# A change to a kernel

A Trainium2 kernel in Tile. Each change is traced through the code before it is run; then its result is given, and at the end why.

## The inputs

From the reference program:

~~~python
D_MODEL = 1024
BATCH = 1
SEQ = 2048
DEPTH = 1
GRID_W = 64
NA_W = D_MODEL // 2
NA_HEAD_DIM = 64
NA_HEADS = NA_W // NA_HEAD_DIM
NA_KH = 8
NA_KW = 16
ML_W = D_MODEL // 2
ML_HEADS = 4
ML_HEAD_DIM = ML_W // ML_HEADS
MIX_W = NA_W + ML_W
ML_CHUNK = 64
CONV_W = 5
EPS = 1e-6
IN_SPLITS = (NA_W,) * 4 + (ML_W,) * 5 + (ML_HEADS,) * 4
IN_W = 4 * NA_W + 5 * ML_W + 4 * ML_HEADS
kernel_name = 'hybrid_natten2d_bimlstm_block'
_drawn_inputs = setup_inputs
def setup_inputs(seed: int = 0) -> dict:
    key = jax.random.key(seed)
    ks = jax.random.split(key, 14)
    D = D_MODEL
    x = jax.random.normal(ks[0], (BATCH, SEQ, D), jnp.float32)
    c = jax.random.normal(ks[1], (BATCH, D), jnp.float32)
    w_ada = jax.random.normal(ks[2], (DEPTH, D, 3 * D), jnp.float32) * (0.5 * D ** -0.5)
    b_ada = jax.random.normal(ks[3], (DEPTH, 3 * D), jnp.float32) * 0.02
    norm_w = 1.0 + 0.1 * jax.random.normal(ks[4], (DEPTH, D), jnp.float32)
    w_in = jax.random.normal(ks[5], (DEPTH, D, IN_W), jnp.float32) * (D ** -0.5)
    n_main = 4 * NA_W + 5 * ML_W
    fgate_base = jnp.linspace(3.0, 6.0, ML_HEADS, dtype=jnp.float32)
    gk = jax.random.split(ks[6], 5)
    b_in = jnp.concatenate([
        0.02 * jax.random.normal(gk[0], (DEPTH, n_main), jnp.float32),
        0.1 * jax.random.normal(gk[1], (DEPTH, ML_HEADS), jnp.float32),
        fgate_base + 0.1 * jax.random.normal(gk[2], (DEPTH, ML_HEADS), jnp.float32),
        0.1 * jax.random.normal(gk[3], (DEPTH, ML_HEADS), jnp.float32),
        fgate_base + 0.1 * jax.random.normal(gk[4], (DEPTH, ML_HEADS), jnp.float32),
    ], axis=-1)
    conv_w = jax.random.normal(ks[7], (DEPTH, CONV_W, 2 * ML_W), jnp.float32) * (CONV_W ** -0.5)
    conv_b = 0.02 * jax.random.normal(ks[8], (DEPTH, 2 * ML_W), jnp.float32)
    rpb = 0.1 * jax.random.normal(ks[9], (DEPTH, NA_HEADS, 2 * NA_KH - 1, 2 * NA_KW - 1), jnp.float32)
    ml_norm_w = 1.0 + 0.1 * jax.random.normal(ks[10], (DEPTH, ML_W), jnp.float32)
    w_out = jax.random.normal(ks[11], (DEPTH, MIX_W, D), jnp.float32) * (MIX_W ** -0.5)
    final_norm_w = 1.0 + 0.1 * jax.random.normal(ks[12], (D,), jnp.float32)
    return {'x': x, 'c': c, 'w_ada': w_ada, 'b_ada': b_ada, 'norm_w': norm_w, 'w_in': w_in,
            'b_in': b_in, 'conv_w': conv_w, 'conv_b': conv_b, 'rpb': rpb, 'ml_norm_w': ml_norm_w,
            'w_out': w_out, 'final_norm_w': final_norm_w}
def setup_inputs(seed=0):
    import zlib
    import numpy as np
    out = dict(_drawn_inputs(seed))
    spreads = {}
    factors = {'b_ada': 3.871, 'norm_w': 2.874, 'conv_b': 49.926, 'rpb': 8.0, 'ml_norm_w': 3.844}
    for name, (base, spread) in spreads.items():
        noise = np.random.default_rng([zlib.crc32(name.encode()), seed]).standard_normal(out[name].shape)
        drawn = base * np.exp(spread * noise) if base else spread * noise
        out[name] = __import__('jax').numpy.asarray(drawn.astype(out[name].dtype))
    for name, factor in factors.items():
        out[name] = (out[name] * factor).astype(out[name].dtype)
    return out
~~~

## The kernel

This version passes the check below. Parts that the changes do not touch are left out, as marked.

~~~python
import itertools
from contextlib import ExitStack
import concourse.bass as bass
import concourse.tile as tile
from concourse import mybir
from concourse.masks import make_identity
F32 = mybir.dt.float32
F32R = mybir.dt.float32r
AF = mybir.ActivationFunctionType
ALU = mybir.AluOpType
PSUM = bass.MemoryType.PSUM
DRAM = bass.MemoryType.DRAM
P = 128
D = 1024
T = 2048
KT = D // P
NG = 4
GT = 512
GRID_W = 64
# ... lines 20 to 35 left out
PR_NR = [11, 15, 15, 12]
PR_T = [0, 1, 1, 2]
PC_C0 = [0, 8, 24, 40]
PC_NK = [24, 32, 32, 24]
# ... lines 40 to 47 left out
class Kernel:
    def __init__(self, tc, x, cT, w_ada, b_ada, norm_w, w_main, w_gate, b_col, b_row, b_gate, conv_w, conv_b,
# ... lines 50 to 52 left out
        self.w_main, self.w_gate, self.b_col, self.b_row = w_main, w_gate, b_col, b_row
# ... lines 54 to 57 left out
    def pool(self, stack, name, **kw):
        return stack.enter_context(self.tc.tile_pool(name=name, **kw))
    def defer(self, fn):
        self.deferred.append(fn)
# ... lines 62 to 73 left out
    def scratch(self):
# ... lines 75 to 78 left out
        self.d_zna = d.tile([16, P, 4, P], F32, name="d_zna")
        self.d_zml = d.tile([16, P, 4, P], F32, name="d_zml")
        self.d_qna = d.tile([2, 2, 16, P, 2, P], F32, name="d_qna")
        self.d_kna = d.tile([2, 512, T], F32, name="d_kna")
        self.d_mix = d.tile([16, P, 4, P], F32, name="d_mix")
        self.d_wo = d.tile([KT, P, D], F32, name="d_wo")
        self.d_fnw = d.tile([1, D], F32, name="d_fnw")
        self.d_gate = d.tile([1, D], F32, name="d_gate")
# ... lines 87 to 91 left out
    def constants(self):
# ... lines 93 to 103 left out
        self.gT = c.tile([P, KT], F32, name="gT")
        self.shT = c.tile([P, KT], F32, name="shT")
# ... lines 106 to 112 left out
    def phase1(self):
        nc, tc = self.nc, self.tc
        left = ExitStack()
        right = ExitStack()
        ht012 = self.pool(left, "ht012", bufs=1)
        self.hhi = [ht012.tile([P, KT, GT], F32R, name=f"hhi{g}") for g in range(3)]
        self.hlo = [ht012.tile([P, KT, GT], F32R, name=f"hlo{g}") for g in range(3)]
        self.gcols = self.pool(right, "gcols", bufs=1, side="right")
        wa = self.pool(right, "wa", bufs=1, side="right")
        self.raw = self.pool(right, "raw", bufs=1, side="right")
# ... lines 123 to 127 left out
        for nm, pl in (("a", wa), ("b", wb)):
            self.wslot.append(tuple(pl.tile([P, KT, 272 if nm == "a" else 256], F32R, name=f"w{part}_{nm}") for part in ("hi", "lo")))
# ... lines 130 to 136 left out
        self.pp = self.pool(ps1a, "pp", bufs=4, space=PSUM)
# ... lines 138 to 141 left out
        self.start(left)
# ... lines 143 to 151 left out
        self.phase1b(left, right)
# ... lines 153 to 155 left out
    def load_w(self, blk, slot, halves=(0, 1)):
        nc = self.nc
        hi, lo = self.wslot[slot]
        for half in halves:
            raw = self.raw.tile([P, 4, 256], F32, tag=f"raw{half}", name=f"raw_{blk}_{half}")
            nc.sync.dma_start(raw, self.w_main[blk, :, 4 * half : 4 * half + 4, :])
            ks = slice(4 * half, 4 * half + 4)
            nc.scalar.activation(hi[:, ks, :256], raw, AF.Copy)
            nc.gpsimd.tensor_tensor(lo[:, ks, :256], raw, hi[:, ks, :256].bitcast(F32), ALU.subtract)
    def start(self, left):
# ... lines 166 to 169 left out
        cact = ada.tile([P, KT], F32, name="cact")
        nc.sync.dma_start(cact, self.cT)
        nc.scalar.activation(cact, cact, AF.Silu)
        acc = ada.tile([P, 2 * D], F32, name="acc")
        bada = ada.tile([P, 24], F32, name="bada")
        nw = ada.tile([P, KT], F32, name="nw")
        xt = {}
        def load_x(tt):
            pool = early if tt // 4 == 2 else xp
            t = pool.tile([P, D], F32, tag="x", bufs=4, name=f"x_{tt}")
            nc.sync.dma_start(t, self.x[tt * P : (tt + 1) * P, :])
            xt[tt] = t
        def prep_x(tts):
# ... lines 183 to 185 left out
            for i, tt in enumerate(tts):
                junk = xp.tile([P, D], mybir.dt.bfloat16, tag="junk", bufs=1, name=f"junk_{tt}")
                nc.scalar.activation(junk, xt[tt], AF.Square, accum_out=ssq[:, i : i + 1])
            nc.vector.tensor_scalar(ssq, ssq, 1.0 / D, EPS, ALU.mult, ALU.add)
            self.rsqrt(xp, rst, ssq, f"x{tts[0]}", nc.gpsimd if tts[0] == 0 else None)
            for i, tt in enumerate(tts):
# ... lines 192 to 195 left out
        def ada_tile(part, q, kt):
            w = ada.tile([P, GT], F32, tag="wada", bufs=7, name=f"wada_{part}_{q}_{kt}")
            c0 = part * D + q * GT
            nc.sync.dma_start(w, self.w_ada[kt * P : (kt + 1) * P, c0 : c0 + GT])
            a = acc[:, c0 : c0 + GT]
# ... lines 201 to 219 left out
        def turned(k):
            tps[k] = self.tp.tile([P, GT], F32, tag="tp", name=f"tp_0_{k}")
            for tt in range(4):
                nc.tensor.transpose(tps[k][:, tt * P : (tt + 1) * P], xt[tt][:, k * P : (k + 1) * P], self.ident)
# ... lines 224 to 238 left out
        def make_h(tiles, k):
# ... lines 240 to 242 left out
            for j, tt in enumerate(tiles):
# ... lines 244 to 252 left out
        for kt in range(KT):
# ... lines 254 to 257 left out
        self.load_w(0, 0, (0,))
        rg = xp.tile([P, KT, 16], F32, name="rg")
# ... lines 260 to 263 left out
        for kt in range(KT):
            ada_tile(0, 0, kt)
        columns(1, 0)
        for k in range(3):
            turned(k)
        columns(0, 0)
        for kt in range(KT):
            ada_tile(1, 1, kt)
        self.load_w(0, 0, (1,))
        self.chain = iter(())
        first = self.vo_first(0)
        for k in range(4):
            first_h(k)
            if k == 0:
                turned(3)
        for k in range(4):
            if k:
                turned(k + 3)
# ... lines 282 to 284 left out
        for kt in range(KT):
            ada_tile(0, 1, kt)
            if kt >= 4:
                scaled(kt)
                if kt == 4:
                    turned(7)
# ... lines 291 to 294 left out
        for k in range(4, KT):
# ... lines 296 to 300 left out
        self.load_w(1, 1)
        self.small_loads()
        def next_h(tiles):
# ... lines 304 to 307 left out
            for k in range(0, KT, 2):
# ... lines 309 to 311 left out
        fills = self.table_fills()
        def fill(g):
            for _ in range(3 if g >= 2 else 0):
                next(fills, None)
        for g in range(NG):
# ... lines 317 to 326 left out
            if not nxt:
                self.load_w(2, 0)
# ... lines 329 to 331 left out
            if g == 1:
# ... lines 333 to 335 left out
                ht3 = self.pool(left, "ht3", bufs=1)
                self.hhi.append(ht3.tile([P, KT, GT], F32R, name="hhi3"))
                self.hlo.append(ht3.tile([P, KT, GT], F32R, name="hlo3"))
        for _ in fills:
            pass
        self.flush()
    def gate_row(self, pool):
        nc = self.nc
        cact = pool.tile([P, KT], F32, name="cact2")
        nc.sync.dma_start(cact, self.cT)
        nc.scalar.activation(cact, cact, AF.Silu)
        acc = pool.tile([P, D], F32, name="gsum")
        buf = [self.wide[:, :D], self.wide[:, D:]]
        def load(kt):
            nc.sync.dma_start(buf[kt % 2], self.w_ada[kt * P : (kt + 1) * P, 2 * D : 3 * D])
# ... lines 351 to 353 left out
        for kt in range(KT):
# ... lines 355 to 358 left out
            if kt + 2 < KT:
# ... lines 360 to 372 left out
    def mm3(self, ps, lhi, llo, rhi, rlo):
        nc = self.nc
        for k in range(KT):
            nc.tensor.matmul(ps, lhi(k), rhi(k), start=(k == 0), stop=False)
            nc.tensor.matmul(ps, lhi(k), rlo(k), start=False, stop=False)
            nc.tensor.matmul(ps, llo(k), rhi(k), start=False, stop=(k == KT - 1))
    def tok_tile(self, ps, slot, tt, width=256):
# ... lines 380 to 388 left out
    def ch_tile(self, ps, slot, sub, g, patch=False):
# ... lines 390 to 399 left out
    def nav_group(self, blk, slot, g):
        nc = self.nc
        c0 = (blk - 4) * 256
        st = self.stage_tile(f"stv_{blk}_{g}")
        for o in range(4):
            ps = self.pp.tile([P, GT], F32, tag="pp", name=f"pv_{blk}_{g}_{o}")
# ... lines 406 to 409 left out
        dst = self.d_vna[g * GT : (g + 1) * GT, c0 : c0 + 256].rearrange("(o p) c -> p o c", p=P)
# ... lines 411 to 413 left out
    def vo_first(self, g):
        hi, lo = self.wslot[0]
        self.firsts = [self.pp.tile([P, GT], F32, tag="pp", name=f"pvo_0_{4 * g + o}") for o in range(4)]
        for k in range(KT):
            for o, ps in enumerate(self.firsts):
                ts = slice(o * P, (o + 1) * P)
                a, b = self.hhi[g][:, k, ts], self.hlo[g][:, k, ts]
                for n, (m, w) in enumerate(((a, hi), (a, lo), (b, hi))):
                    self.nc.tensor.matmul(ps[:, :272], m, w[:, k, :], start=(k == 0 and n == 0), stop=(k == KT - 1 and n == 2))
            yield
    def vo_group(self, h, slot, g, first=None):
# ... lines 425 to 434 left out
                ps = self.pp.tile([P, GT], F32, tag="pp", name=f"pvo_{h}_{tt}")
# ... lines 436 to 455 left out
    def tables_columns(self, ct):
        nc = self.nc
        c0 = (0, 16, 48)[ct]
        k0 = (0, 8, 40)[ct]
        for i in range(16):
            c = c0 + i
# ... lines 462 to 488 left out
    def tok_blocks(self, chain_pool):
        self.wide = chain_pool.tile([P, 2 * D], F32, name="wide")
# ... lines 491 to 493 left out
        for n, blk in enumerate(order):
            self.load_w(blk + 1, (blk + 1) % 2)
# ... lines 496 to 507 left out
    def gate_chain(self, pool, gates):
        nc = self.nc
        rows_done = itertools.count()
        def new(name, shape=None):
# ... lines 512 to 515 left out
        def transposed(src, name):
            ps = self.sp.tile([P, GT], F32, tag="sp", name=f"ps_{name}")
            nc.tensor.transpose(ps[:, :P], src, self.ident)
            return ps[:, :P]
        gi, gf = new("gi"), new("gf")
# ... lines 521 to 524 left out
        i_r, f_r = new("i_r"), new("f_r")
# ... lines 526 to 528 left out
        a = new("absf")
# ... lines 530 to 532 left out
        lf = new("lf")
# ... lines 534 to 536 left out
        b, g, ml = new("b_r"), new("g_r"), new("ml_r")
# ... lines 538 to 546 left out
        ends = new("ends", (P, 2))
        for j, src in enumerate((b, ml)):
            nc.vector.tensor_copy(ends[fw, j : j + 1], src[fw, CH - 1 : CH])
            nc.vector.tensor_copy(ends[bw, j : j + 1], src[bw, 0:1])
# ... lines 551 to 554 left out
        line = lambda i, n: self.wide[0:1, i * CH : (i + n) * CH]
# ... lines 556 to 570 left out
        mlast = new("mlast", (1, 8, NC))
        nc.vector.tensor_sub(mlast, mnew, bl)
        dec = new("dec", (1, 8, NC))
# ... lines 574 to 584 left out
        mcol = new("mcol", (P, 2))
        nc.vector.tensor_copy(mcol, ps2[:, 0:2])
        nmlast = new("nmlast", (P, 1))
        nc.vector.tensor_scalar(nmlast, mcol[:, 1:2], -1.0, None, ALU.mult)
        yield
        m = new("m_r")
        nc.vector.tensor_scalar(m, ml, mcol[:, 0:1], None, ALU.max)
        mneg = new("mneg_r")
# ... lines 593 to 595 left out
        w_r, in_r, gu_r = new("w_r"), new("in_r"), new("gu_r")
# ... lines 597 to 602 left out
        for i, (name, src) in enumerate((("g", g), ("w", w_r), ("inter", in_r), ("guard", gu_r))):
            t = self.gtile[:, 1 + i].rearrange("p (d h c) -> p d h c", d=2, h=MH)
            nc.vector.tensor_copy(t.rearrange("p d h c -> p (d h c)"), transposed(src, f"c_{name}"))
            self.cols[name] = t
            yield
    def decays(self, pool, beside):
# ... lines 609 to 614 left out
        tiles = {}
        def load(n):
            h, gi = groups[n]
            flat = pool.tile([P, D], F32, tag=("wgate", "gacc")[n % 2], bufs=1, name=f"dec_{h}_{gi}")
            t = flat.rearrange("p (d c t) -> p d c t", d=2, c=4)
            for d in range(2):
                r = d * 64 + h * NC + 4 * gi
                src = self.d_mneg[r : r + 4].rearrange("r t -> (r t)").unsqueeze(0)
                nc.sync.dma_start(flat[:, d * 512 : (d + 1) * 512], src.broadcast_to([P, 512]))
# ... lines 624 to 627 left out
        for n, (h, gi) in enumerate(groups):
# ... lines 629 to 644 left out
    def gated_out(self, pool):
        nc = self.nc
        gate = pool.tile([P, D], F32, name="gate")
        nc.sync.dma_start(gate, self.d_gate.broadcast_to([P, D]))
        halves = [(k, slice(j * GT, (j + 1) * GT)) for k in range(KT) for j in range(2)]
# ... lines 650 to 657 left out
        for n, (k, cs) in enumerate(halves):
            raw = raws.pop(n)
            nc.vector.tensor_tensor(raw, raw, gate[:, cs], ALU.mult)
            nc.sync.dma_start(self.d_wo[k][:, cs], raw)
# ... lines 662 to 665 left out
    def conv_blocks(self, pool):
# ... lines 667 to 670 left out
        for i, (blk, kind, pair) in enumerate(order):
            slot = blk % 2
            if i + 1 < len(order):
                self.load_w(order[i + 1][0], (blk + 1) % 2)
# ... lines 675 to 679 left out
            for sub in range(2):
                ct = 2 * pair + sub
                bias = self.bcol[:, (12 if kind == "q" else 16) + ct : (13 if kind == "q" else 17) + ct]
                for g in range(NG):
                    ps = self.pp.tile([P, GT], F32, tag="pp", name=f"pc_{blk}_{sub}_{g}")
# ... lines 685 to 694 left out
                    steps.append(self.conv_group(pool, u, kind, ct, g))
# ... lines 696 to 703 left out
    def conv_step(self, steps):
        for st in list(steps):
            if next(st, "end") == "end":
                steps.remove(st)
    def conv_group(self, pool, u, kind, ct, g):
        nc = self.nc
        yield
        acc = pool.tile([P, GT], F32, tag="acc", bufs=4, name=f"acc_{kind}_{ct}_{g}")
        cc = ct + (0 if kind == "q" else 4)
        for j in range(5):
            src, w = u[:, j : GT + j], self.cw[:, cc, j : j + 1]
            if j == 0:
                nc.vector.tensor_scalar(acc, src, w, None, ALU.mult)
            else:
                nc.vector.scalar_tensor_tensor(acc, src, w, acc, ALU.mult, ALU.add)
        nc.scalar.activation(acc, acc, AF.Silu, bias=self.cb[:, cc : cc + 1])
        yield
        j = 0 if kind == "q" else 1
        dst = self.d_ck[ct, 4 * g : 4 * g + 4, :, 385 + j * CH : 385 + (j + 1) * CH].rearrange("c p t -> p c t")
        nc.sync.dma_start(dst, acc.rearrange("p (c t) -> p c t", t=CH))
        yield
        if kind == "q":
            return
        ps = self.tp.tile([P, GT], F32, tag="tp", name=f"kt_{ct}_{g}")
        for o in range(4):
            nc.tensor.transpose(ps[:, o * P : (o + 1) * P], acc[:, o * CH : (o + 1) * CH], self.ident)
        st = self.stage_tile(f"stk_{ct}_{g}")[:, :, 0:128]
        nc.scalar.activation(st, ps.rearrange("p (a q) -> p a q", a=4), AF.Copy, scale=KSCALE)
        d2 = self.d_ck[ct, 4 * g : 4 * g + 4, :, 0:128].rearrange("o p c -> p o c")
        nc.sync.dma_start(d2, st)
    def nq_load(self, i, s):
        nc = self.nc
        raw = self.raw.tile([P, 4, 256], F32, tag="raw0", name=f"rawq_{i}").rearrange("p a b -> p (a b)").rearrange("p (k c) -> p k c", k=KT)
        nc.sync.dma_start(raw, self.w_main[10 + s // 2, :, :, (s % 2) * P : (s % 2 + 1) * P])
        return i, s, raw
    def nq_split(self, i, s, raw):
        nc = self.nc
        hi, lo = self.wslot[0]
        cs = slice((i % 2) * P, (i % 2 + 1) * P)
        if s < 12:
            nc.scalar.activation(hi[:, :, cs], raw, AF.Copy)
            nc.gpsimd.tensor_tensor(lo[:, :, cs], raw, hi[:, :, cs].bitcast(F32), ALU.subtract)
        else:
            nc.scalar.activation(hi[:, :, cs], raw, AF.Copy, scale=-0.125)
            nc.vector.scalar_tensor_tensor(lo[:, :, cs], raw, -0.125, hi[:, :, cs].bitcast(F32), ALU.mult, ALU.subtract)
    def nq_gen(self):
        nc = self.nc
        whi, wlo = self.wslot[0]
        both, upper, lower = range(NG), (3, 2), (1, 0)
        turns = [(s, both) for s in (0, 1, 2, 3)] + [(s, upper) for s in (4, 5, 6, 7, 8, 9, 10, 11, 12, 14, 13, 15)]
        turns += [(s, lower) for s in (8, 9, 10, 11, 4, 5, 6, 7)]
        turns += [(15, (1, 0)), (14, (1, 0)), (13, (1,)), (12, (1, 0)), (13, (0,))]
        order = [(i, s, g) for i, (s, gs) in enumerate(turns) for g in gs]
        needs = [i for i, (s, gs) in enumerate(turns) if i == 1 or i > 1 and s != turns[i - 2][0]]
        raw = self.nq_load(needs[0], turns[needs[0]][0])
        late, parity = [], False
        for i, s, g in order:
            off = (i % 2) * P
            kind, ct = ("mz", "nz", "k", "q")[s // 4], s % 4
            patch = kind != "k"
            col = {"mz": 20, "nz": 8, "k": 4, "q": 0}[kind] + ct
            bias = self.bcol[:, col : col + 1]
            ps = self.pp.tile([P, GT], F32, tag="pp", name=f"pq_{s}_{g}")
            for k in range(KT):
                w1, w2 = whi[:, k, off : off + P], wlo[:, k, off : off + P]
                for n, (w, h) in enumerate(((w1, self.hhi), (w1, self.hlo), (w2, self.hhi))):
                    nc.tensor.matmul(patch_ps(ps) if patch else ps, w, self.htok(h, g, k, patch), start=(k == 0 and n == 0), stop=(k == KT - 1 and n == 2))
# ... lines 771 to 775 left out
                    if k == 2 and n == 0:
                        if needs and needs[0] == i + 1:
                            needs.pop(0)
                            self.nq_split(*raw)
                            if needs:
                                raw = self.nq_load(needs[0], turns[needs[0]][0])
                    if k < KT - 1 or n < 2:
# ... lines 783 to 792 left out
            else:
                both = self.raw.tile([P, 1024], F32R, tag="raw1", name=f"qst_{s}_{g}")
            hv, lv = both[:, 0:512], both[:, 512:1024]
            if kind in ("mz", "nz"):
                hv = hv.bitcast(F32)
                nc.scalar.activation(hv, ps, AF.Silu, bias=bias)
                dst = (self.d_zna if kind == "nz" else self.d_zml)[4 * g : 4 * g + 4, :, ct].rearrange("a p q -> p a q")
                nc.scalar.dma_start(dst, hv.rearrange("p (a q) -> p a q", a=4))
                self.zdone.add((kind, ct, g))
            else:
                nc.scalar.activation(hv, ps, AF.Identity, bias=bias)
                nc.vector.scalar_tensor_tensor(lv, ps, bias, hv.bitcast(F32), ALU.add, ALU.subtract)
                for e, part in enumerate((hv, lv)):
                    src = part.bitcast(F32).rearrange("p (a q) -> p a q", a=4)
                    if kind == "q":
                        dst = self.d_qna[e, ct // 2, 4 * g : 4 * g + 4, :, ct % 2].rearrange("a p q -> p a q")
                    else:
                        dst = self.d_kna[e, ct * P : (ct + 1) * P, g * GT : (g + 1) * GT].rearrange("p (a q) -> p a q", a=4)
                    late.append((dst, src))
            if (s, g) in ((15, 3), (15, 2)):
                self.freed.append(g)
# ... lines 814 to 816 left out
    def pump(self, n):
        self.owed += n
        while self.owed >= 1:
            if next(self.fill, "end") == "end":
                self.left = 0
                if not self.queue:
                    self.owed = 0
                    return
                self.fill = self.queue.pop(0)
            else:
                self.owed -= 1
                self.left -= 1
    def phase1b(self, left, right):
# ... lines 830 to 834 left out
        self.pp = self.pool(pps, "pp2", bufs=2, space=PSUM)
        self.ms = self.pool(self.pss, "ms", bufs=1, space=PSUM)
        self.fill, self.left, self.queue = self.nq_gen(), 16 * NG * KT * 3, []
        self.freed, self.steps = [], 0
        self.owed = 0
# ... lines 840 to 849 left out
        self.pump(PUMP0)
        next(passes[0][1])
        for j, (steps, cur) in enumerate(passes):
# ... lines 853 to 859 left out
        self.stacks = [pps, right, left]
    def close(self):
        self.last_z()
        while self.norms or self.turns or self.ends or self.stores:
            self.close_step()
            self.pump(PUMP3)
# ... lines 866 to 869 left out
    def kk_jobs(self):
        flat = lambda t: t.rearrange("p a b -> p (a b)")
        self.kk = [flat(t) for g in (3, 2) for t in (self.hhi[g], self.hlo[g])]
        def load(ct, e):
            src = self.d_kna[e, ct * P : (ct + 1) * P, T // 2 :]
            self.nc.sync.dma_start(self.kk[ct][:, e * T + T // 2 : (e + 1) * T].bitcast(F32), src)
        return [[((3, 2)[ct // 2], lambda a=(ct, e): load(*a)) for e in range(2)] for ct in range(4)]
    def job(self, n=1):
        while n and self.jobs and (self.jobs[0][0] is None or self.jobs[0][0] in self.freed):
# ... lines 879 to 892 left out
    def ml_pass1(self, ml, h):
        nc = self.nc
        self.st = [[None] * NC for _ in range(2)]
        tiles, wvs = {}, {}
# ... lines 897 to 914 left out
        for i in range(NC - 1):
# ... lines 916 to 924 left out
            for d in range(2):
                c = i if d == 0 else NC - 1 - i
                n = c + 1 if d == 0 else c - 1
                new = ml.tile([P, 129], F32, tag=f"st{d}_{n}", name=f"st_{h}_{d}_{n}")
                if i == 0:
                    nc.vector.tensor_copy(new, dc[:, d, :129])
                else:
                    nc.vector.scalar_tensor_tensor(new, self.st[d][c], self.decay[:, d * 4 + h, c : c + 1], dc[:, d, :129], ALU.mult, ALU.add)
                self.st[d][n] = new
            self.pump(PUMP1)
            yield
    def ml_pass2(self, ml, h):
# ... lines 937 to 945 left out
        def load_z(gi):
            while ("mz", h, gi) not in self.zdone:
                self.pump(1)
            if h == MH - 1 and gi == NG - 1:
                t = self.p2.tile([P, 4, P], F32, tag="pt", bufs=4, name="zt_last")
            else:
                t = self.mle.tile([P, 4, CH], F32, tag="zt", bufs=1, name=f"zt_{h}_{gi}")
            nc.scalar.dma_start(t, self.d_zml[4 * gi : 4 * gi + 4, :, h].rearrange("a p q -> p a q"))
            zt[gi] = t
# ... lines 955 to 961 left out
        def combine(c):
# ... lines 963 to 965 left out
            dirs = [d for d in range(2) if st[d][c] is not None]
# ... lines 967 to 1008 left out
        def normalise(c):
# ... lines 1010 to 1012 left out
            if o == 0 and gi not in zt:
                load_z(gi)
            nc.scalar.activation(t, t, AF.Identity, bias=m[:, o : o + 1], scale=y[:, o : o + 1])
            self.turns.append(lambda: turn(c))
        def turn(c):
# ... lines 1018 to 1022 left out
            self.ends.append(lambda: end(c, ps))
        def end(c, ps):
# ... lines 1025 to 1027 left out
            if o == 3:
                src = zt[gi]
                out = self.d_mix[4 * gi : 4 * gi + 4, :, h].rearrange("a p q -> p a q")
                self.stores.append(lambda: nc.scalar.dma_start(out, src))
# ... lines 1032 to 1037 left out
        for c in range(NC):
# ... lines 1039 to 1045 left out
            self.pump(PUMP2 / 2)
# ... lines 1047 to 1049 left out
            self.pump(PUMP2 / 2)
            if c == NC - 1:
                moments(c)
                self.last_z = lambda: load_z(NG - 1)
# ... lines 1054 to 1071 left out
        for _ in range(3):
            eng.tensor_tensor(t, y, y, ALU.mult)
            eng.tensor_tensor(t, t, v, ALU.mult)
            eng.tensor_scalar(t, t, -0.5, 1.5, ALU.mult, ALU.add)
            eng.tensor_tensor(y, y, t, ALU.mult)
    def phase2(self):
        nc = self.nc
        flat = lambda t: t.rearrange("p a b -> p (a b)")
        kk = self.kk
        wohi = [flat(self.hhi[g])[:, k * D : (k + 1) * D] for g in (0, 1) for k in range(4)]
        wolo = [flat(self.hlo[g])[:, k * D : (k + 1) * D] for g in (0, 1) for k in range(4)]
        mixes = [flat(t) for t in self.wslot[0]]
        rgt = ExitStack()
        p = self.p2 = self.pool(rgt, "p2", bufs=1, side="right")
        few = self.mle
        patches = [4 * r + c for c in range(4) for r in ((3, 2, 1, 0) if c % 2 == 0 else (0, 1, 2, 3))]
        pos = {b: i for i, b in enumerate(patches)}
        b0, last_b = patches[0], patches[-1]
        after = dict(zip(patches, patches[1:]))
        geo = []
        for b in range(16):
            pr, pc = divmod(b, 4)
            nr, nkc = PR_NR[pr], PC_NK[pc]
            rpc = ROWS_PER_CHUNK[nr, nkc]
            nch = -(-nr // rpc)
            geo.append((pr, pc, nr, nkc, nr * nkc, rpc, nch))
        xg = self.x.rearrange("(r c) d -> r c d", c=GRID_W)
        og = self.out[0].rearrange("(r c) d -> r c d", c=GRID_W)
        vg = self.d_vna.rearrange("(r c) d -> r c d", c=GRID_W)
        L = {b: {} for b in range(16)}
# ... lines 1102 to 1107 stand in the diff
        units = []
        for b in patches:
            again = units and kind(b) == kind(units[-1][0])
            order = range(4) if not units or not (again == (units[-1][1] == 3)) else range(3, -1, -1)
            units += [(b, ct) for ct in order]
        NU = len(units)
        def load_q(i):
# ... lines 1115 to 1122 stand in the diff
                r0 = PR_R0[pr] + i * rpc
                key = (pc, r0) if nkc == 32 else (b, r0)
                if key not in chunks and most:
# ... lines 1126 to 1140 stand in the diff
        def load_m(b):
            nc.gpsimd.dma_start(mix_parts(b)[1][:, 4:, :].bitcast(F32), self.d_mix[b])
        def load_x(b):
            pr, pc = divmod(b, 4)
            src = xg[8 * pr : 8 * pr + 8, 16 * pc : 16 * pc + 16, :]
            if b == last_b:
                L[b]["x"] = [p.tile([P, 512], F32, tag="v", bufs=6, name=f"xr_{b}_{i}") for i in range(2)]
                for i, x in enumerate(L[b]["x"]):
                    nc.gpsimd.dma_start(x, src[:, :, 512 * i : 512 * i + 512])
                return
            x = flat(self.raw.tile([P, 4, 256], F32, tag=f"raw{pos[b] % 2}", name=f"xr_{b}"))
            nc.gpsimd.dma_start(x, src)
            L[b]["x"] = [x[:, 512 * i : 512 * i + 512] for i in range(2)]
            L[b]["row"] = x
        tabs = [[p.tile([P, 480], F32, name=f"tab{i}{j}") for j in range(2)] for i in range(2)]
        place, follows, user = [], {}, {}
        for u, (b, ct) in enumerate(units):
            same = [w for w in (u - 1, u - 3) if w >= 0 and units[w][1] == ct and units[w][0] != b and kind(units[w][0]) == kind(b)]
            place.append(place[same[0]] if same else (1 - place[u - 1] if u else 0))
            if not same:
                follows[user.get(place[u], -1 - place[u])] = u
            user[place[u]] = u
        def load_tab(u, j):
            b, ct = units[u]
            nk = geo[b][4]
            (nc.gpsimd if u < 2 else nc.sync).dma_start(tabs[place[u]][j][:, :nk], self.d_t[PR_T[b // 4]][PC_T[b % 4]][2 * ct + j])
        def load_w(k):
            (nc.gpsimd if k < 4 else nc.sync).dma_start(wolo[k].bitcast(F32), self.d_wo[k])
        self.lastload = load_w
        def split_w(k):
            nc.scalar.activation(wohi[k], wolo[k].bitcast(F32), AF.Copy)
            nc.vector.tensor_tensor(wolo[k], wolo[k].bitcast(F32), wohi[k].bitcast(F32), ALU.subtract)
        split, done = set(), []
        U = {}
        def scores(pair):
            made = {}
            for u in pair:
                b, ct = units[u]
                pr, pc, nr, nkc, nk, rpc, nch = geo[b]
                q, c = qs[(u // 2) % 3], ct % 2
                rs = slice(PR_R0[pr], PR_R0[pr] + nr)
                cs = slice(PC_C0[pc], PC_C0[pc] + nkc)
                keys = [kk[ct][:, e * T : (e + 1) * T].rearrange("p (r c) -> p r c", c=GRID_W)[:, rs, cs] for e in range(2)]
                made[u] = [pS.tile([P, 512], F32, tag="pS", name=f"pS_{u}_{j}")[:, :nk] for j in range(2)]
                for n, (e, f) in enumerate(((0, 0), (1, 0), (0, 1))):
                    for j, ps in enumerate(made[u]):
                        js = slice(j * HD, (j + 1) * HD)
                        o = ps.rearrange("p (r c) -> p r c", c=nkc)
                        nc.tensor.matmul(o, q[js, e, c, :], keys[f][js], start=(n == 0), stop=(n == 2))
            for u in pair:
                nk = geo[units[u][0]][4]
                pts = []
                sums = few.tile([P, 2], F32, tag="sums", bufs=3, name=f"sums_{u}")
                for j, ps in enumerate(made[u]):
# ... lines 1195 to 1198 left out
                    pts.append(pt)
# ... lines 1200 to 1202 left out
        def normalised(u):
            nk = geo[units[u][0]][4]
            pts, sums = U[u]
            nc.vector.reciprocal(sums, sums)
            for j in range(2):
                nc.vector.tensor_scalar(pts[j][:, :nk], pts[j][:, :nk], sums[:, j : j + 1], None, ALU.mult)
            U[u] = pts
        def turned(u, j):
            pr, pc, nr, nkc, nk, rpc, nch = geo[units[u][0]]
            cs = rpc * nkc
            ps = pT.tile([P, 4, P], F32, tag="pT", name=f"pT_{u}_{j}")
            for i in range(nch):
                nc.tensor.transpose(ps[:cs, i, :], U[u][j][:, i * cs : (i + 1) * cs], self.ident)
            t = p.tile([P, 4, P], F32, tag="pt", bufs=4, name=f"pt_{u}_{j}")
            nc.scalar.activation(t[:cs, :nch, :], ps[:cs, :nch, :], AF.Copy)
            U[u][j] = t
        def values(pair):
            po = pO.tile([P, 2, P], F32, tag="pO", name=f"pO_{pair[0]}")
            for u in pair:
                b, ct = units[u]
                nch = geo[b][6]
                pt = U.pop(u)
                for i in range(nch):
                    v, n = L[b]["v"][i]
                    for j in range(2):
                        h = 2 * ct + j
                        nc.tensor.matmul(po[j * HD : (j + 1) * HD, ct % 2, :], v[:n, h * HD : (h + 1) * HD], pt[j][:n, i, :], start=(i == 0), stop=(i == nch - 1))
            return po
        def gated(pair, po):
            b, ct = units[pair[0]]
            c0 = ct // 2 * 2
            z = zs[pos[b] % 2][:, c0 : c0 + 2, :]
            nc.vector.tensor_mul(z, po, z)
# ... lines 1236 to 1242 stand in the diff
            split.add((b, half))
            hi, lo = (part[:, 4 * half : 4 * half + 4, :] for part in mix_parts(b))
            nc.vector.tensor_tensor(lo, mix_source(b, half), hi.bitcast(F32), ALU.subtract)
        def outproj(b):
            lb = L[b]
            hi, lo = mix_parts(b)
            end = b not in after
            pieces = [slice(0, 512), slice(512, 768), slice(768, 1024)] if end else [slice(0, 512), slice(512, 1024)]
            ssq = few.tile([P, 4], F32, tag="var", bufs=2, name=f"fss_{b}")
            halves = ((4, 5, 6, 7), (0, 1), (2, 3)) if b == b0 else ((4, 5, 6, 7), (0, 1, 2, 3))
            parts = [(i, ks) for ks in halves for i in range(2)]
            if end:
                parts += [(2, ks) for ks in halves]
            nxt = after.get(after.get(b))
            ys = {}
            for i, ks in parts:
                cs = pieces[i]
                if i not in ys:
                    ys[i] = self.pp.tile([P, 512], F32, tag="pp", name=f"y_{b}_{i}")[:, : cs.stop - cs.start]
                y = ys[i]
                assert (b, ks[0] // 4) in split
                if ks[0] == 0 and i == 0 and nxt is not None:
                    load_m(nxt)
                for k in ks:
                    for n, (m, w) in enumerate(((hi, wohi), (hi, wolo), (lo, wohi))):
                        nc.tensor.matmul(y, m[:, k, :], w[k][:, cs], start=(k == 4 and n == 0), stop=(k == 3 and n == 2))
                        if k != 3 or n < 2:
                            yield
                if ks[-1] == 3:
                    x = lb["x"][cs.start // 512][:, cs.start % 512 : (cs.stop - 1) % 512 + 1]
                    nc.vector.tensor_add(x, x, y)
                    at = i + 3 - len(pieces)
                    square = lambda x=x, y=y, at=at: nc.scalar.activation(y, x, AF.Square, accum_out=ssq[:, at : at + 1])
                    if end:
                        square()
                    else:
                        self.squares.append(square)
                    if end and i == 1:
                        nc.vector.tensor_add(ssq[:, 1:2], ssq[:, 0:1], ssq[:, 1:2])
                        nc.vector.tensor_scalar(ssq[:, 1:2], ssq[:, 1:2], 1.0 / D, EPS, ALU.mult, ALU.add)
                    if end:
                        nc.gpsimd.tensor_tensor(x, x, fnw[0][:, cs].bitcast(F32), ALU.mult)
                yield
            L.pop(b)
            done.append(b)
            rst = few.tile([P, 1], F32, tag="rst", bufs=2, name=f"frs_{b}")
            var = few.tile([P, 1], F32, tag="fvar", bufs=2, name=f"fvar_{b}")
            pr, pc = divmod(b, 4)
            to = og[8 * pr : 8 * pr + 8, 16 * pc : 16 * pc + 16, :]
            def scale():
                if not end:
                    nc.vector.tensor_scalar(ssq[:, 1:2], ssq[:, 1:2], 1.0 / D, EPS, ALU.mult, ALU.add)
                nc.vector.scalar_tensor_tensor(var, ssq[:, 2:3], 1.0 / D, ssq[:, 1:2], ALU.mult, ALU.add)
                self.rsqrt(few, rst, var, f"f{b}")
                if end:
                    left, right = lb["x"]
                    nc.scalar.activation(left, left, AF.Copy, scale=rst)
                    nc.scalar.dma_start(to[:, :, : D // 2], left)
                    nc.vector.tensor_scalar(right, right, rst, None, ALU.mult)
                    nc.sync.dma_start(to[:, :, D // 2 :], right)
                else:
                    self.todo += [lambda: None, store]
            def store():
                x = lb["row"]
                nc.vector.scalar_tensor_tensor(x, x, rst, fnw[0].bitcast(F32), ALU.mult, ALU.mult)
                nc.gpsimd.dma_start(to, x)
                if nxt not in (None, last_b):
                    self.todo += [lambda: None, lambda: load_x(nxt)]
            if end:
                self.between.append(scale)
            else:
                self.squares.append(lambda: self.between.append(scale))
        for i in (0, 1):
            load_q(i)
            for j in range(2):
                load_tab(follows.pop(-1 - i), j) if j else load_tab(follows[-1 - i], j)
        self.close()
        pss = ExitStack()
        pS = self.pool(pss, "pS", bufs=4, space=PSUM)
        pT = self.pool(pss, "pT", bufs=1, space=PSUM)
        pO = self.pool(pss, "pO", bufs=1, space=PSUM)
        pbuf = [few.tile([P, 512], F32, tag=tag, bufs=bufs, name=f"pbuf_{i}") for i, (tag, bufs) in enumerate((("hm", 2), ("hm", 2), ("zt", 1)))]
        pbuf.append(p.tile([P, 512], F32, name="pbuf_3"))
        for t in pbuf:
# ... lines 1327 to 1341 stand in the diff
        }
        def loads(n):
            b, ct = units[n]
            i = n % 4
            nb = after.get(b)
            if b == last_b and i == 1:
                load_x(b)
            if nb is not None and i:
                load_v(nb, 1 if i < 3 else 4)
                if i == 2 and b != b0:
                    load_z(nb)
        self.flush()
        while self.left > 108 or self.jobs:
            self.pump(3)
            self.job()
            self.flush()
        self.between, self.squares = [], []
        def step():
            if self.between:
                self.between.pop(0)()
            self.step_todo()
# ... lines 1363 to 1368 stand in the diff
            if m:
                load_q(m + 2)
            if new:
                scores(new)
            if old:
                po = values(old)
            if new:
                normalised(new[0])
            if old:
# ... lines 1378 to 1417 stand in the diff
            while len(done) < len(patches):
                finish()
                while self.between:
                    self.between.pop(0)()
                while self.todo:
                    self.todo.pop(0)()
                self.pump(24)
            for fn in self.between + self.todo:
                fn()
        pss.close()
        rgt.close()
        for st in self.stacks:
            st.close()
def body(tc, *args):
    Kernel(tc, *args).run()
_INS = ['x', 'cT', 'w_ada', 'b_ada', 'norm_w', 'w_main', 'w_gate', 'b_col', 'b_row', 'b_gate', 'conv_w', 'conv_b', 'rpb', 'ml_w', 'w_out', 'fnw']
_OUTS = [((1, 2048, 1024), 'float32')]
def layout(inputs):
    import numpy as np
    a = {k: np.asarray(v) for k, v in inputs.items()}
    w_in = a["w_in"][0]
    b_in = a["b_in"][0]
    def cols(c0):
        return list(range(c0, c0 + 256))
    blocks = []
    for h in range(MH):
        blocks.append(list(range(ML_V + 128 * h, ML_V + 128 * h + 128)) + list(range(ML_O + 128 * h, ML_O + 128 * h + 128)))
# ... lines 1445 to 1457 stand in the diff
        "b_gate": a["b_ada"][0][None, 2 * D :],
        "conv_w": a["conv_w"][0].reshape(5, 8, P).transpose(2, 1, 0),
        "conv_b": a["conv_b"][0].reshape(8, P).T,
        "rpb": a["rpb"][0],
        "ml_w": a["ml_norm_w"][0].reshape(MH, P).T,
        "w_out": a["w_out"][0].reshape(KT, P, D).transpose(1, 0, 2),
        "fnw": a["final_norm_w"][None],
    }
    return {k: np.ascontiguousarray(v) for k, v in got.items()}
def kernel(**inputs):
    import numpy as _np
    import concourse.bacc as _bacc
    import concourse.tile as _tile
    from concourse import mybir as _mybir
    from concourse.bass_utils import run_bass_kernel_spmd as _run
    laid = layout(inputs)
    nc = _bacc.Bacc("TRN2", target_bir_lowering=False, num_devices=1)
    arrays, args = {}, []
    for name in _INS:
        a = laid[name]
        arrays[f"in_{name}_dram"] = a
        args.append(nc.dram_tensor(f"in_{name}_dram", a.shape, _mybir.dt.from_np(a.dtype), kind="ExternalInput").ap())
    for i, (shape, dtype) in enumerate(_OUTS):
        dt = _mybir.dt.from_np(_np.dtype(dtype))
        args.append(nc.dram_tensor(f"out_{i}_dram", shape, dt, kind="ExternalOutput").ap())
    with _tile.TileContext(nc) as tc:
        body(tc, *args)
    r = _run(nc, [arrays], core_ids=[0])
    return r.results[0]["out_0_dram"]
~~~

## The check

Each version is built for the chip and then run in the instruction-level simulator with its race detector on. The run must end, and the outputs must be finite and agree with the reference within bounds. A version can fail by a data race, a semaphore race, a deadlock, NaN or inf, wrong values, a read of memory that it has not written, or a refusal by the build. The simulator fills memory that was never written with NaN and refuses most reads of bytes that still belong to an earlier tile. Tile gives a tile its slot at its first write; tiles of one tag take their slots in the order in which the code first writes them, while other ready work may be reordered; a deadlock over slots is found when the kernel is built. The race detector takes semaphore waits and drains, with what follows from them, as order. Queue order serves between TensorE's matmuls and transposes, except in the row-tile case below; on another engine it does not order a compute instruction's write after an earlier compute instruction's read, whatever the distance. It also counts as data races, when nothing orders them, two engines on one PSUM bank and 32-partition quadrant, reads included; two matmuls from different row tiles of one tiling mode into one bank and quadrant; and two Pool instructions in which different Q7 cores both read or both write the same 16 partitions, the cores being counted from each operand's start partition. A wait on an engine's compute instruction covers its earlier compute instructions. Most reads of SBUF or PSUM bytes last written under another tensor's name are refused, padding included.

## Change 1, to the kernel above

~~~diff
--- before.py
+++ after.py
@@ -1102,6 +1102,7 @@
         fnw = []
         qs = [p.tile([P, 2, 2, P], F32R, name=f"qs{i}") for i in range(3)]
         zs = [p.tile([P, 4, P], F32, name="zs"), self.gtile[:, 0:4]]
+        m0 = p.tile([P, 4, P], F32, name="m0")
         chunks = {}
         def kind(b):
             return PR_T[b // 4], PC_T[b % 4]
@@ -1115,8 +1116,8 @@
             if 2 * i >= NU:
                 return
             b, c0 = units[2 * i][0], min(units[2 * i][1], units[2 * i + 1][1])
-            (nc.gpsimd if i < 3 else nc.sync).dma_start(qs[i % 3].bitcast(F32), self.d_qna[:, c0 // 2, b].rearrange("e p c q -> p e c q"))
-        def load_v(b, most=4):
+            (nc.gpsimd, nc.gpsimd, nc.scalar, nc.sync)[min(i, 3)].dma_start(qs[i % 3].bitcast(F32), self.d_qna[:, c0 // 2, b].rearrange("e p c q -> p e c q"))
+        def load_v(b, most=4, queue=nc.gpsimd):
             pr, pc, nr, nkc, nk, rpc, nch = geo[b]
             up = pc % 2 == 0
             for i in reversed(range(nch)) if up else range(nch):
@@ -1126,15 +1127,15 @@
                     most -= 1
                     n = rpc if nkc == 32 else min(rpc, nr - i * rpc)
                     chunks[key] = p.tile([P, 512], F32, tag="v", bufs=6, name=f"v_{b}_{i}")
-                    nc.gpsimd.dma_start(chunks[key][: n * nkc, :], vg[r0 : r0 + n, PC_C0[pc] : PC_C0[pc] + nkc, :])
+                    queue.dma_start(chunks[key][: n * nkc, :], vg[r0 : r0 + n, PC_C0[pc] : PC_C0[pc] + nkc, :])
             L[b]["v"] = [
                 (chunks.get(((pc if nkc == 32 else b), PR_R0[pr] + i * rpc)), min(rpc, nr - i * rpc) * nkc) for i in range(nch)
             ]
         def load_fnw():
             fnw.append(self.qst.tile([P, 1032], F32R, tag="st", name="fnw")[:, :D])
             nc.sync.dma_start(fnw[0].bitcast(F32), self.d_fnw.broadcast_to([P, D]))
-        def load_z(b):
-            nc.gpsimd.dma_start(zs[pos[b] % 2], self.d_zna[b])
+        def load_z(b, queue=nc.gpsimd):
+            queue.dma_start(zs[pos[b] % 2], self.d_zna[b])
         def mix_parts(b):
             m = mixes[pos[b] % 2]
             return [m[:, i * D : (i + 1) * D].rearrange("p (c q) -> p c q", c=8) for i in range(2)]
@@ -1236,7 +1237,7 @@
         def mix_source(b, half):
             if half == 0:
                 return zs[pos[b] % 2]
-            return zs[1] if b == b0 else mix_parts(b)[1][:, 4:, :].bitcast(F32)
+            return m0 if b == b0 else mix_parts(b)[1][:, 4:, :].bitcast(F32)
         def mix_high(b, half):
             nc.scalar.activation(mix_parts(b)[0][:, 4 * half : 4 * half + 4, :], mix_source(b, half), AF.Copy)
         def mix_low(b, half):
@@ -1327,15 +1328,16 @@
             nc.vector.memset(t, 0.0)
         b1 = patches[1]
         extra = {
-            (0, 0): [lambda: nc.sync.dma_start(zs[1], self.d_mix[b0]), lambda: load_v(b0)],
-            (0, 1): [lambda: load_z(b0), lambda: load_q(2)],
-            (1, 2): [lambda: load_w(4), lambda: load_w(5), lambda: load_w(6), lambda: load_w(7)],
+            (0, -1): [lambda: load_v(b0, 4, nc.scalar), lambda: load_z(b0, nc.scalar), lambda: load_q(2)],
+            (0, 2): [lambda: nc.scalar.dma_start(m0, self.d_mix[b0]), lambda: load_z(b1)],
+            (1, 3): [lambda: load_w(4), lambda: load_w(5), lambda: load_w(6), lambda: load_w(7)],
             (2, 0): [lambda: split_w(4)],
-            (2, 1): [lambda: load_z(b1), lambda: split_w(5)],
+            (2, 1): [lambda: split_w(5)],
             (2, 2): [lambda: split_w(6), lambda: load_x(b0)],
             (2, 3): [lambda: split_w(7)],
-            (3, 0): [lambda: split_w(0)],
-            (3, 1): [lambda: split_w(1), lambda: load_m(b1)],
+            (3, -1): [lambda: load_m(b1)],
+            (3, 0): [lambda: mixed(b0, 0), lambda: split_w(0)],
+            (3, 1): [lambda: split_w(1)],
             (3, 2): [lambda: split_w(2), lambda: load_x(b1)],
             (3, 3): [lambda: split_w(3)],
             (4, 0): [load_fnw],
@@ -1363,6 +1365,11 @@
         def finish():
             while self.squares:
                 self.squares.pop(0)()
+        def mixed(b, half):
+            mix_high(b, half)
+            mix_low(b, half)
+            if half:
+                self.queue.append(outproj(b))
         def slot(m):
             new = (2 * m, 2 * m + 1) if 2 * m < NU else ()
             old = (2 * m - 2, 2 * m - 1) if m else ()
@@ -1378,40 +1385,33 @@
                 gated(old, po)
             if new:
                 normalised(new[1])
-            b = units[old[0]][0] if old and old[0] % 4 == 2 else None
-            def mixed(half):
-                if b is not None:
-                    mix_high(b, half)
-                    mix_low(b, half)
-                    if half:
-                        self.queue.append(outproj(b))
+            b = units[old[0]][0] if m > 2 and old[0] % 4 == 2 else None
             for n in new:
                 loads(n)
             if not new:
-                mixed(1)
-                mixed(0)
+                mixed(b, 1)
+                mixed(b, 0)
                 for _ in range(2):
                     self.pump(12)
                     finish()
                     step()
                 return
-            fills = [10, 9, 9, 8, 8] if m < 2 else [6, 5, 5, 4, 4]
-            self.pump(fills[0])
-            for n, (u, j) in enumerate([(u, j) for u in new for j in range(2)]):
-                turned(u, j)
-                if n % 2:
-                    step()
-                finish()
-                if n == 1:
-                    if m == 2:
-                        self.pump(max(0, self.left) + 1)
-                        self.owed = 0
-                    mixed(1)
-                if n == 2:
-                    mixed(0)
+            fills = [8, 7, 7, 7, 7] if m < 3 else [6, 5, 5, 4, 4]
+            for n in range(-1, 4):
+                if n >= 0:
+                    turned(new[n // 2], n % 2)
+                    if n % 2:
+                        step()
+                    finish()
+                    if n in (1, 2) and b is not None:
+                        mixed(b, n % 2)
                 for fn in extra.pop((m, n), ()):
                     fn()
                 self.pump(fills[n + 1])
+            if m == 2:
+                self.pump(max(0, self.left) + 1)
+                self.owed = 0
+                mixed(b0, 1)
         with self.tc.manual_schedule():
             for m in range(NU // 2 + 1):
                 slot(m)
@@ -1445,13 +1445,16 @@
     for base in (NA_V, ML_K, ML_Q, ML_Z, NA_Z, NA_K, NA_Q):
         blocks += [cols(base), cols(base + 256)]
     w3 = w_in.reshape(KT, P, -1).transpose(1, 0, 2)
+    def block(n):
+        w = w3[:, :, blocks[n]]
+        return w if n < 10 else w.reshape(P, KT, 2, P).transpose(0, 2, 1, 3).reshape(P, KT, 2 * P)
     got = {
         "x": a["x"][0],
         "cT": a["c"][0].reshape(KT, P).T,
         "w_ada": a["w_ada"][0],
         "b_ada": a["b_ada"][0].reshape(24, P).T,
         "norm_w": a["norm_w"][0].reshape(KT, P).T,
-        "w_main": np.stack([w3[:, :, b] for b in blocks]),
+        "w_main": np.stack([block(n) for n in range(len(blocks))]),
         "w_gate": w3[:, :, GATES:],
         "b_col": np.concatenate([b_in[s : s + 512].reshape(4, P).T for s in (NA_Q, NA_K, NA_Z, ML_Q, ML_K, ML_Z)], axis=1),
         "b_row": np.concatenate([b_in[b] for b in blocks[:6]] + [b_in[GATES:]])[None],
~~~

### Trace

1. The hunks in order.
- Hunk 1: a new SBUF tile `m0`, [P, 4, P] F32, in pool `p2`.
- Hunk 2: `load_q(2)` moves from the GpSimd queue to the ScalarE queue; `load_v` gains a `queue` argument.
- Hunk 3: `load_v` and `load_z` issue on `queue`, default `nc.gpsimd`.
- Hunk 4: `mix_source(b0, 1)` returns `m0` in place of `zs[1]`.
- Hunk 5: the `extra` table is re-keyed, with keys `(0, -1)` and `(3, -1)`; `d_mix[b0]` loads into `m0`; `load_z(b1)`, `load_m(b1)` and `load_w(4..7)` move; `mixed(b0, 0)` is added at `(3, 0)`.
- Hunk 6: `mixed` is lifted out of `slot` and takes `b`.
- Hunk 7: `b` is `None` for `m <= 2`; `fills` change; the loop runs `n` from -1; the drain of `self.left` and `mixed(b0, 1)` go to the end of slot 2.
- Hunk 8: `layout` builds `w_main` through `block(n)`, which permutes blocks with `n >= 10`.

2. Hunk 8, which blocks are permuted. `for h in range(MH)` appends 4 blocks, numbers 0 to 3 (`blocks[:6]` for `b_row` and `c0 = (blk - 4) * 256` in `nav_group` agree). The loop over `(NA_V, ML_K, ML_Q, ML_Z, NA_Z, NA_K, NA_Q)` adds two each: NA_V 4, 5; ML_K 6, 7; ML_Q 8, 9; ML_Z 10, 11; NA_Z 12, 13; NA_K 14, 15; NA_Q 16, 17. Blocks 10 to 17 are those read by `nq_load` through `self.w_main[10 + s // 2, ...]` for s = 0 to 15, matching the kinds `("mz", "nz", "k", "q")[s // 4]`.

3. What the permutation does. `w` has shape [128, 8, 256]. `w.reshape(P, KT, 2, P).transpose(0, 2, 1, 3)` gives [p, half, k, c], flat offset half·1024 + k·128 + c per partition. `reshape(P, KT, 2 * P)` regroups this as [p, k', c'] with offset k'·256 + c'. So new[p, k', j·128 + c] holds half = k' // 4 and k = (2k' + j) mod 8. The shape is still [128, 8, 256], so `np.stack` and the DRAM declaration succeed.

4. Does the reader follow the new layout? The line is printed and no hunk touches it: `nc.sync.dma_start(raw, self.w_main[10 + s // 2, :, :, (s % 2) * P : (s % 2 + 1) * P])`, with `raw` viewed as `p k c`, k = 8. It takes j = s % 2 and all k'.
- s = 0 (j = 0): `raw[:, k']` should be w[k', half 0]. It receives, for k' = 0..7, (half 0, k 0), (0, 2), (0, 4), (0, 6), (1, 0), (1, 2), (1, 4), (1, 6). Only k' = 0 is right.
- s = 1 (j = 1): wanted half 1, k = k'. Received: (0, 1), (0, 3), (0, 5), (0, 7), (1, 1), (1, 3), (1, 5), (1, 7). Only k' = 7 is right.
- s = 15, the last: block 17, j = 1, the same pattern as s = 1.

5. Following it downstream. `nq_split` copies `raw` into `hi[:, :, cs]` and `lo[:, :, cs]` without reordering k. `nq_gen` takes `whi[:, k, off : off + P]` against `self.htok(h, g, k, patch)`, so weight rows of contraction tile 2k' meet activations of tile k', and half the tiles come from the other 128 output columns. Turn 0 is not in `needs` (`i == 1 or i > 1 and ...`), so its weights come from another load whose lines are left out; that load is unchanged too, and turns 1 onward suffice. The mLSTM gate z, the attention gate z, the keys and the queries are therefore projected with the wrong weights, on every schedule.

6. Finite or not? The permuted weights are the same entries, all written, with the same spread of D^-0.5, so z, k and q keep their scale. `Silu` of such z is finite. The exponent of the softmax sits in lines left out; the scores q·k keep the distribution they have with correct weights, so overflow is no likelier. The damage is wrong, finite numbers in both halves of the mix.

7. Hunks 1 and 4, `m0`. It costs 4·128·4 = 2048 bytes a partition; the SBUF total cannot be formed from the printed lines. Its writer is `nc.scalar.dma_start(m0, self.d_mix[b0])` at `(0, 2)`; its first reader is `mixed(b0, 1)` at the end of slot 2. The last stores of `d_mix` are issued in `self.close()`, traced before the slots. Both sides are F32, so ScalarE's queue performs no cast, which the Trainium skill, "DMA: Bandwidth & Descriptors", reserves for GpSimd. Written before read, legal.

8. Hunks 2 and 3. `qs[2].bitcast(F32)` from `d_qna`, `v` chunks from `d_vna`, `zs[0]` from `d_zna`: plain F32 copies. `load_q(2)` runs at `(0, -1)`; slot 0 skips `load_q(m + 2)` through `if m:`; `qs[2]` is first read by `scores` in slot 2. `load_v(b0, ...)` precedes `values` in slot 1. One question: `load_z(b0)` and `load_q(2)` now come before the pumps of slot 0, while `nq_gen` has up to 108 steps left. The closing turns are s = 15, 14, 13, 12 for g = 1, 0, and `b0` = 12 lies in g = 3 with its `nz` tiles done in the upper turns. `load_q(2)` serves `b1` = 8, g = 2, also upper. Both sources are complete.

9. `zs[1]` and the mix buffers. `load_z(b1)` at `(0, 2)` writes `zs[1]`, no longer shared with the mix of `b0`; `d_zna[8]` is g = 2, done; first use is `gated` in slot 3. `mixes` alias `wslot[0]`, which `nq_gen` reads until it ends. The drain `self.pump(max(0, self.left) + 1)` stands before `mixed(b0, 1)`, `load_m(b1)` at `(3, -1)` and `mixed(b0, 0)` at `(3, 0)`, so no weight is overwritten early.

10. The `hhi`/`hlo` aliases. `wolo[4..7]` lie in `hlo[1]`. `load_w(4..7)` at `(1, 3)` follows pumps of 36 in slot 0 and 8 + 7 + 7 + 7 = 29 in slot 1, 65 steps. From 108 left, 43 remain; the last items are (12, 0) and (13, 0), 48 steps, both g = 0, after (12, 1) ends 60 steps in. Group 1 is finished, taking 24 steps an item. `split_w(4)` at `(2, 0)` writes `hhi[1]`, equally free.

11. `outproj(b0)` is queued at the end of slot 2. In slot 3 the first pump is 6 and the second 5, within parts `(0, (4,5,6,7))` of 12 steps, with `split_w(4..7)` done in slot 2. `assert (b, ks[0] // 4) in split` for half 0 is reached after 24 steps; `mixed(b0, 0)` ran at `(3, 0)`. Pumps through slot 3 total 6 + 5 + 5 + 4 + 4 = 24, so k = 0, 1 follow `split_w(0..3)`. The order holds.

12. Weighing. The rescheduling traces clean; the 2 KiB of `m0` is a possible refusal that the printed lines cannot confirm. The layout of blocks 10 to 17 changes while `nq_load` keeps the old indexing, which is certain on every schedule and reads only written memory. The forecast is a run that ends with finite outputs far from the reference.

Verdict before the run: it gives wrong values (chance of passing: 3 in 100).

### Result

The version deadlocked.

~~~text
DeadlockException: Deadlock detected!
Tile y_8_0_10951 (needed by I-10952, InstMatmult from kernel.py::1269) is waiting for a slot of tag 'pp' of pool 'pp2' (bufs=2); all of that tag's slots are held by y_12_0_10712, y_12_1_10743.
If the tiles on a line above must be live at the same time, raise bufs= for their tag or give some of them another tag.
  line 1486, in kernel: with _tile.TileContext(nc) as tc:
~~~

## Trying a fix

The message has `y_8_0` waiting for one of two `pp` slots held by `y_12_0` and `y_12_1`. Hunk 7 queues `outproj(12)` after slot 2, losing 13 steps. Slots 3 and 4 pump 48. The `y_12_0` square is appended at step 46; slot 5's first pump (49-54) reaches `y_8_0` at 53. `finish()` follows `turned`, whose ScalarE copy needs a later TensorE transpose: a cycle. The same lag leaves 696 steps at slot 32, where `outproj` of the fourteenth patch needs 702 before its mix is overwritten. Restoring 13 steps in slot 3 cures both, unlike an earlier `finish()`. Two hidden faults: slot 3's `loads(6)` overwrites `zs[0]` before `mixed(b0, 0)`, so that belongs in slot 2; `nq_load` must follow `block(n)`, as step 4 found.

~~~diff
--- before.py
+++ after.py
@@ -734,7 +734,7 @@
     def nq_load(self, i, s):
         nc = self.nc
-        raw = self.raw.tile([P, 4, 256], F32, tag="raw0", name=f"rawq_{i}").rearrange("p a b -> p (a b)").rearrange("p (k c) -> p k c", k=KT)
-        nc.sync.dma_start(raw, self.w_main[10 + s // 2, :, :, (s % 2) * P : (s % 2 + 1) * P])
-        return i, s, raw
+        raw = self.raw.tile([P, 4, 256], F32, tag="raw0", name=f"rawq_{i}")
+        nc.sync.dma_start(raw, self.w_main[10 + s // 2, :, 4 * (s % 2) : 4 * (s % 2) + 4, :])
+        return i, s, raw.rearrange("p a b -> p (a b)").rearrange("p (k c) -> p k c", k=KT)
     def nq_split(self, i, s, raw):
         nc = self.nc
@@ -1337,5 +1337,5 @@
             (2, 3): [lambda: split_w(7)],
             (3, -1): [lambda: load_m(b1)],
-            (3, 0): [lambda: mixed(b0, 0), lambda: split_w(0)],
+            (3, 0): [lambda: split_w(0)],
             (3, 1): [lambda: split_w(1)],
             (3, 2): [lambda: split_w(2), lambda: load_x(b1)],
@@ -1397,5 +1397,5 @@
                     step()
                 return
-            fills = [8, 7, 7, 7, 7] if m < 3 else [6, 5, 5, 4, 4]
+            fills = [8, 7, 7, 7, 7] if m < 3 else [9, 7, 7, 7, 7] if m == 3 else [6, 5, 5, 4, 4]
             for n in range(-1, 4):
                 if n >= 0:
@@ -1413,4 +1413,5 @@
                 self.owed = 0
                 mixed(b0, 1)
+                mixed(b0, 0)
         with self.tc.manual_schedule():
             for m in range(NU // 2 + 1):
~~~

Slot 3 now pumps 37, as far as the passing kernel had come by its end, so slot 4 reaches step 48 at n = 0 and `finish()` precedes step 53. At slot 32 the count is 709, past 702. Step 27, the first use of `wohi[0]`, falls after `split_w(0)` to `split_w(2)`. The main risks are turn 0's weight load in left-out lines, likely also through `nq_load`, and an unseen ordering fault on the ScalarE queue. Chance of passing: 80 in 100.

The patched version passed the check.

The pass confirms the four edits together, in the simulator and not on a chip; no edit ran alone, so the needs of `zs[0]`, `nq_load` and slot 32 rest on the code. The patch cures the deadlock for the check. It pumps 37 steps in slot 3 against 24, and gives up the move of `mixed(b0, 0)` into that slot. By the code, and not run, a `finish()` traced before `ys[i]` is allocated would end the deadlock alone. Turn 0's load was a guess at left-out lines.

## Why change 1 failed

A `y` tile keeps its `pp` slot until its last access, the ScalarE `Square` that `self.squares.append(square)` defers to `finish()`. Under `manual_schedule()` that square must be traced before any ScalarE work that waits for TensorE work behind the matmul needing the slot. Before the change, `outproj(b0)` had 5 + 4 + 4 steps pumped in slot 2, so a `finish()` fell between steps 48 and 53.

By the code, a buffer's last read must also be traced before the write that reuses it: `zs[0]` is read for `b0` before `load_z` of the third patch, and a mix before the mix two patches later. A host layout and its reader must change together.

On a chip. The build stops while the instructions are being ordered, so no program exists and nothing reaches a chip.

The trace in hindsight. Step 11 stopped at slot 3 with "The order holds." It checked `split_w` and the assert, but never followed `outproj(b0)` to its end or asked when a `pp` slot returns. Step 12's "The rescheduling traces clean" rested on that, and so did its false forecast of a run that ends. The printed `"pp2", bufs=2`, `self.squares.append(square)` and the place of `finish()` after `turned` were enough: two pumps meet across a slot boundary, 4 + 6 steps, with no `finish()` between them.

Step 11 also miscounted. Its count "of 12 steps" omits the trailing `yield`; the parts over k = 4 to 7 take 13, and the half-0 assert runs at step 27, not after 24.

Step 9 placed `mixed(b0, 0)` at `(3, 0)` and checked only the mix buffers, not its source `zs[0]`, which `loads` refills earlier in slot 3.

Steps 2 to 4 hold by reading: `nq_load` kept the old indexing against `block(n)`. Step 5's conclusion holds too, but its "contraction tile 2k'" fits only even s and small k': by step 3 the tile is (2k' + s % 2) mod 8. Its wrong values are not run, since the build stopped first. The patched version does not have that fault; it reads the slice `4 * (s % 2) : 4 * (s % 2) + 4`.

To carry over. When a change moves the start of a pumped generator or alters the pump counts, count every `yield` through to the next generator's first tile. At that point check that the deferred last access of an earlier tile of the same tag has been traced, or at least stands on its engine ahead of any work that waits for what the new tile's first write holds up. Check likewise that each moved read of a shared buffer is still traced before the load that refills it.
